# A change to a kernel

A Trainium2 kernel in Tile. Each change is traced through the code before it is run; then its result is given, and at the end why.

## The inputs

From the reference program:

~~~python
D_MODEL = 1024
BATCH = 1
SEQ = 128
DEPTH = 1
DEC_BATCH = 1
DEC_SEQ = 1024
PAST_LEN = 128
GRID_W = 64
N_DIR = 2
RWKV_HEADS = 8
RWKV_HEAD_DIM = 64
RWKV_WIDTH = RWKV_HEADS * RWKV_HEAD_DIM
DECAY_LORA = 64
ICLR_LORA = 64
GATE_LORA = 128
MLSTM_HEADS = 4
MLSTM_HEAD_DIM = 128
MLSTM_WIDTH = MLSTM_HEADS * MLSTM_HEAD_DIM
MLSTM_CHUNK = 64
D_FF = 2816
RMS_EPS = 1e-6
RWKV_GN_EPS = 64e-5
MLSTM_GN_EPS = 1e-5
DECAY_SCALE = 0.606531
RWKV_COLS = 3 * RWKV_WIDTH + N_DIR * DECAY_LORA + N_DIR * ICLR_LORA + GATE_LORA
MLSTM_COLS = 4 * MLSTM_WIDTH + 2 * N_DIR * MLSTM_HEADS
GATE_COLS = 2 * D_MODEL
IN_COLS = RWKV_COLS + MLSTM_COLS + GATE_COLS
kernel_name = 'bidir_rwkv7_mlstm_prefix_dit_step'
_first_inputs = setup_inputs
_narrow_inputs = setup_inputs
~~~

The reference program's inputs, by name, type and shape:

~~~text
x_prompt: float32 [1, 128, 1024]
x_sample: float32 [1, 1024, 1024]
c: float32 [1, 1024]
state_rwkv: float32 [1, 1, 2, 8, 64, 64]
state_mlstm_C: float32 [1, 1, 2, 4, 128, 128]
state_mlstm_n: float32 [1, 1, 2, 4, 128]
state_mlstm_m: float32 [1, 1, 2, 4]
c_ctx: float32 [1024]
ada_w: float32 [1, 1024, 6144]
ada_b: float32 [1, 6144]
norm_g: float32 [1, 4, 1024]
w_in: float32 [1, 1024, 6032]
rwkv_mu: float32 [1, 1920]
rwkv_w0: float32 [1, 2, 512]
rwkv_w_up: float32 [1, 2, 64, 512]
rwkv_a0: float32 [1, 2, 512]
rwkv_a_up: float32 [1, 2, 64, 512]
rwkv_g_up: float32 [1, 128, 512]
rwkv_kk_scale: float32 [1, 512]
rwkv_k_a: float32 [1, 512]
rwkv_r_k: float32 [1, 8, 64]
rwkv_lnx_g: float32 [1, 512]
rwkv_lnx_b: float32 [1, 512]
mlstm_conv: float32 [1, 3, 3, 1024]
mlstm_gate_b: float32 [1, 2, 2, 4]
mlstm_gn_g: float32 [1, 512]
w_branch_rwkv: float32 [1, 512, 1024]
w_branch_mlstm: float32 [1, 512, 1024]
w_out: float32 [1, 1024, 1024]
ffn_up: float32 [1, 1024, 5632]
ffn_conv: float32 [1, 3, 3, 2816]
ffn_conv_b: float32 [1, 2816]
ffn_down: float32 [1, 2816, 1024]
~~~

## The kernel

This version passes the check below. Parts that the changes do not touch are left out, as marked.

~~~python
from contextlib import ExitStack
import numpy as np
import concourse.bass as bass
import concourse.tile as tile
from concourse import mybir
F32 = mybir.dt.float32
F32R = mybir.dt.float32r
AF = mybir.ActivationFunctionType
ALU = mybir.AluOpType
PSUM = bass.MemoryType.PSUM
DRAM = bass.MemoryType.DRAM
T = 1152
NB = 9
G3 = 384
D = 1024
LC = 64
# ... lines 17 to 30 left out
        for j in (-1, 0, 1):
            if i == 0 and j == 0:
                continue
            wt = w(3 * (i + 1) + j + 1)
            r0, r1 = max(0, -i), min(16, 16 - i)
            c0, c1 = max(0, -j), min(64, 64 - j)
            o = out[:, r0:r1, c0:c1]
            v.scalar_tensor_tensor(o, img[:, r0 + i:r1 + i, c0 + j:c1 + j], wt, o, op0=ALU.mult, op1=ALU.add)
            if i == 0:
                o = acc[:, max(0, -j):128 - max(0, j)]
                v.scalar_tensor_tensor(o, raw[:, max(0, j):128 - max(0, -j)], wt, o, op0=ALU.mult, op1=ALU.add)
def tile_kernel(tc, A, O, dbg=None, stop=None):
    with ExitStack() as ctx:
# ... lines 44 to 54 stand in the diff
            return dbg[name]
# ... lines 56 to 70 stand in the diff
    pst = [ExitStack()]
    def banks(**kw):
        pst[0].close()
        pst[0] = ExitStack()
        for nm, n in kw.items():
            rings[nm] = pst[0].enter_context(tc.tile_pool(name=nm, bufs=n, space=PSUM))
    def psg(shape, name="pg"):
        return rings["pg"].tile(shape, F32, tag="pg", name=name)
    def pss(shape, name="ps"):
        return rings["ps"].tile(shape, F32, tag="ps", name=name)
    def psf(shape, name="pf"):
        return rings["pf"].tile(shape, F32, tag="pf", name=name)
    ctx.callback(lambda: pst[0].close())
    banks(pg=3, ps=5)
    def xrows(b):
        return A["x_prompt"][0] if b == 0 else A["x_sample"][0][128 * (b - 1):128 * b]
# ... lines 87 to 92 left out
    bond = dram("bond", [4, 128, T])
    sgdd = dram("sgdd", [128, T])
    yrd = dram("yrd", [4, 128, T])
    qkd = dram("qkd", [NB, 128, 8, 128])
    vmd = dram("vmd", [NB, 128, 4, 128])
    sod = dram("sod", [NB, 128, 4, 128])
    gtd = dram("gtd", [16, T])
    red = dram("red", [2, 36, 2])
    mpd = dram("mpd", [2, 4, NB])
# ... lines 102 to 105 left out
    x1d = dram("x1d", [NB, 128, D])
    wp = pool("wp", 2)
    zsc = ExitStack()
    zst = [pool("zst", 3, zsc)]
    st0 = ExitStack()
    awp = pool("awp", 3, st0)
    xp = pool("xin", 1, st0)
    crp = pool("crp", 1, st0)
    cr = crp.tile([128, 8, 2], F32, name="cr")
    dma(cr[:, :, 0], A["c_ctx"].rearrange("(p k) -> p k", k=8))
    dma(cr[:, :, 1], A["c"][0].rearrange("(p k) -> p k", k=8))
    xts = []
    def load_x(b):
        xt = xp.tile([128, D], F32, name="xt", tag="xt", bufs=NB)
        dma(xt, xrows(b))
        xts.append(xt)
    ident = cst.tile([128, 128], F32, name="ident")
    gp.memset(ident, 0.0)
    gp.affine_select(ident, ident, pattern=[[-1, 128]], compare_op=ALU.not_equal, fill=1.0, base=0,
                     channel_multiplier=1)
    sel = cst.tile([128, 2], F32, name="sel")
    gp.memset(sel, 0.0)
    for j in range(4):
        gp.affine_select(sel, sel, pattern=[[-1, 2]], compare_op=ALU.not_equal, fill=1.0, base=-32 * j,
                         channel_multiplier=1)
    eps6 = cst.tile([128, 1], F32, name="eps6")
    gp.memset(eps6, 1e-6)
    mhalf = cst.tile([128, 8], F32, name="mhalf")
    gp.memset(mhalf, -0.5)
    par = cst.tile([128, 512], F32, name="par")
    off = {}
    prow = pool("prow", 1, st0)
    def load_params(b0, b1, dma_, row):
        rows = {b: row[:, 128 * (b - b0):128 * (b - b0) + 128] for b in range(b0, b1)}
        gp.memset(row[:, 0:128 * (b1 - b0)], 0.0)
        pos = 0
        for item in PARAM_ROWS:
            if item is None:
# ... lines 144 to 146 left out
            ap = A[nm]
# ... lines 148 to 159 left out
        for b in range(b0, b1):
            pt = psg([128, 128], "ptpar")
            pe.transpose(pt, rows[b], ident)
            v.tensor_copy(par[:, 128 * b:128 * b + 128], pt)
    load_params(0, 1, pdma, prow.tile([128, 128], F32, name="prow"))
# ... lines 165 to 168 left out
    gp.memset(ones, 1.0)
    blk = cst.tile([128, 128], F32, name="blk")
    gp.memset(blk, 0.0)
    gp.memset(blk[0:64, 0:64], 1.0)
    gp.memset(blk[64:128, 64:128], 1.0)
    msk = cst.tile([128, 2, 128], F32, name="msk")
    gp.memset(msk, 1.0)
    for h in range(2):
        r = slice(64 * h, 64 * h + 64)
        for d in range(2):
            for inc in range(2):
                sgn = 1 if d == 0 else -1
                gp.affine_select(msk[r, d, 64 * inc:64 * inc + 64], msk[r, d, 64 * inc:64 * inc + 64],
                                 pattern=[[sgn, 64]], compare_op=ALU.is_ge, fill=0.0,
# ... lines 183 to 188 left out
    wa = A["ada_w"][0].rearrange("(p k) n -> p k n", k=8)
    def mod_cols(c0, n, na, aw_, rowpool, ps_):
        rows = []
        for c in range(c0, c0 + n, 512):
# ... lines 193 to 203 left out
            rows.append(row)
        nb = n // 128
        pt = ps_([128, nb, 2], "pmt")
# ... lines 207 to 209 left out
        v.tensor_tensor(modT[:, b0:b0 + nb, :], pt,
                        P("ada_b", b0, nb).unsqueeze(2).to_broadcast([128, nb, 2]), op=ALU.add)
    def ng(i):
        return P("norm_g", 8 * i, 8).unsqueeze(2).to_broadcast([128, 8, 2])
# ... lines 214 to 219 left out
    wa2 = A["ada_w"][0][:, 0:2 * D].rearrange("(p k) (a n) -> p k a n", k=8, a=2)
    def mods1(f):
        aw = awp.tile([128, 8, 2, 128], F32, name="aw")
        dma(aw, wa2[:, :, :, 128 * f:128 * f + 128])
        pm = pss([128, 256], "pmod")
# ... lines 225 to 231 left out
    def mods1b(f, row):
        pt = pss([128, 2, 2], "pmt")
        for j in range(2):
            pe.matmul(pt[:, j, :], row[:, 128 * j:128 * j + 128], sel, start=True, stop=True)
        v.tensor_tensor(modT[:, f:f + 9:8, :], pt, par[:, off["ada_b"] + f:off["ada_b"] + f + 9:8].unsqueeze(2)
                        .to_broadcast([128, 2, 2]), op=ALU.add)
        v.scalar_tensor_tensor(sc1[:, f, :], modT[:, 8 + f, :], 1.0, P("norm_g", f).to_broadcast([128, 2]),
                               op0=ALU.add, op1=ALU.mult)
    def rstd_of(src, dst, eps, n):
        s.activation(dst, src, AF.Sqrt, bias=eps[:src.shape[0]], scale=1.0 / n)
        v.reciprocal(dst, dst)
    ssx = crp.tile([128, NB], F32, name="ssx")
    def norm_x(g):
        g3 = slice(3 * g, 3 * g + 3)
        for b in range(3 * g, 3 * g + 3):
            sq = xp.tile([128, D], F32, name="sq", tag="sq", bufs=2)
            if g == 1:
                v.scalar_tensor_tensor(sq, xts[b], 1.0, xts[b], op0=ALU.mult, op1=ALU.mult,
                                       accum_out=ssx[:, b:b + 1])
# ... lines 251 to 255 left out
    def mod_x(g, fs=range(8)):
        for f in fs:
# ... lines 258 to 263 left out
            for a, b, c in ((0, 1, 0), (1, 3, 1)) if g == 0 else ((0, 3, 1),):
# ... lines 265 to 267 left out
                else:
                    s.activation(hf[:, a:b], pt[:, a:b], AF.Identity, scale=sc1[:, f, c:c + 1],
                                 bias=sh1[:, f, c:c + 1])
# ... lines 271 to 305 left out
        pt = (ps_ or psg)([128, G3])
# ... lines 307 to 363 left out
        for (w2, _), pt in zip(first, pts):
# ... lines 365 to 367 left out
    for (_, ev), pt in zip(first, pts):
# ... lines 369 to 408 left out
    def solve(r, d, e, spare=None):
# ... lines 410 to 416 left out
        X = Xf.rearrange("n (i c) -> n i c", c=32)
# ... lines 418 to 445 left out
    def zm_o(f):
        so = stage()
# ... lines 448 to 451 left out
    def zm_v(f):
# ... lines 453 to 457 left out
        for q in range(3):
            pt = pss([128, 3, 128], "ptvm")
            for j in range(3):
                b = 3 * q + j
                pe.transpose(pt[:, j, :], vf[:, 128 * b:128 * b + 128], ident)
            s.activation(vs[:, G3 * q:G3 * q + G3], pt.rearrange("p a b -> p (a b)"), AF.Copy)
        adma(vmd[:, :, f, :].rearrange("b p t -> p b t"), vs.rearrange("p (b t) -> p b t", t=128))
    def zm_qk(f):
# ... lines 466 to 473 left out
        adma(qkd[:, :, f, :].rearrange("b p t -> p b t"), acc.rearrange("p (b t) -> p b t", t=128))
    def wl_pos(d, g):
        if d == 0:
            return [(slice(6 * g, 6 * g + 6), slice(0, 6), None)]
        if g == 0:
            return [(slice(0, 2), slice(0, 2), -1), (slice(14, 18), slice(2, 6), -1)]
        return [(slice(14 - 6 * g + 0, 20 - 6 * g), slice(0, 6), -1)]
    FILL = [[(zm_o, 0), (zm_qk, 0), (zm_gates, 0), (zm_qk, 1)],
# ... lines 482 to 485 left out
    for p in range(4):
        pc = slice(128 * p, 128 * p + 128)
        wraw = stage()[:, 0:512]
        wup = [pp.tile([128, 4, 128], F32R, name=f"wup{i}", tag=f"wup{i}") for i in range(2)]
        for i, nm in enumerate(("rwkv_w_up", "rwkv_a_up")):
            for h in range(2):
                dma(wraw[64 * h:64 * h + 64, 256 * i:256 * i + 256].rearrange("r (d c) -> r d c", d=2),
                    A[nm][0][:, :, pc].rearrange("d r c -> r d c"))
# ... lines 494 to 503 left out
        sq = pp.tile([128, T], F32, name="sqk", tag="zmisc")
        s.activation(sq, kt, AF.Square, scale=P("rwkv_kk_scale", p))
        for g in range(3):
            gs = slice(G3 * g, G3 * g + G3)
            pt = pss([128, G3], "ptss")
            pe.matmul(pt, blk, sq[:, gs], start=True, stop=True)
# ... lines 510 to 515 left out
        for d in range(2):
# ... lines 517 to 519 left out
            for g in range(3):
                gs = slice(G3 * g, G3 * g + G3)
                pt = pss([128, G3], "ptw")
                for i in range(2):
                    pe.matmul(pt, wup[i][:, d], twd[d][:, gs], start=(i == 0), stop=(i == 1))
                s.activation(cs_[:, gs], pt, AF.Sigmoid, bias=P("rwkv_w0", 4 * d + p))
                pt = pss([128, G3], "pta")
                for i in range(2):
                    pe.matmul(pt, wup[i][:, 2 + d], zad[d][:, gs], start=(i == 0), stop=(i == 1))
                s.activation(at_[:, gs], pt, AF.Sigmoid, bias=P("rwkv_a0", 4 * d + p))
            for g in range(3):
                gs = slice(G3 * g, G3 * g + G3)
                cg = slice(6 * g, 6 * g + 6)
# ... lines 533 to 545 left out
                for n, c, st in wl_pos(d, g):
                    v.tensor_copy(WL[:, n, d, p:p + 1] if st is None else WL[:, n, d, p:p + 1][:, ::st],
# ... lines 548 to 567 left out
                pt = pss([128, 6, LC], "ptA")
                for c in range(6):
                    for h in range(2):
                        hr = slice(64 * h, 64 * h + 64)
                        pe.matmul(pt[hr, c, :], BK[hr, c, 0, :], KR[hr, c, 0, :], start=True, stop=True)
# ... lines 573 to 580 left out
            elif p > 0:
                solve(p - 1, d, gp)
            if d == 0:
                fill = iter(FILL[p])
                fn, f = next(fill)
                fn(f)
        vst = pp.tile([128, NB, 128], F32, name="vst", tag="zmisc")
        for q in range(3):
            pt = pss([128, 3, 128], "ptv")
            for j in range(3):
                b = 3 * q + j
                pe.transpose(pt[:, j, :], vt[:, 128 * b:128 * b + 128], ident)
            s.activation(vst[:, 3 * q:3 * q + 3, :], pt, AF.Copy)
        for h in range(2):
            adma(Vd[h, :, p].rearrange("(b t) c -> t b c", t=128), vst[:, :, 64 * h:64 * h + 64])
        v.scalar_tensor_tensor(kds, rt, P("rwkv_r_k", p), kds, op0=ALU.mult, op1=ALU.mult)
        for g in range(3):
            gs = slice(G3 * g, G3 * g + G3)
            pt = pss([128, G3], "ptbn")
            pe.matmul(pt, blk, kds[:, gs], start=True, stop=True)
            v.tensor_tensor(vt[:, gs], pt, vt[:, gs], op=ALU.mult)
        dma(bond[p], vt)
        for fn, f in fill:
            fn(f)
    stp.close()
    if stop in ("prep", "sol"):
        return
    def zg_groups(fs):
# ... lines 609 to 611 left out
        for i, f in enumerate(fs):
# ... lines 613 to 615 left out
            for g in range(3):
# ... lines 617 to 624 left out
                s.activation(sg[:, G3 * g:G3 * g + G3], pt, AF.Tanh, scale=0.5)
                if g == 2:
                    adma(sgz[f], sg)
                yield
    def fill(n):
        for _ in range(n):
            next(zq, None)
    banks(pg=2, ps=3, pf=3)
    zsc.close()
    zst[0] = pool("zst2", 2, zsc)
    mpc = ExitStack()
    yhp = pool("yh", 1, mpc)
    ysum = yhp.tile([128, NCH, 4, 64], F32, name="ysum", tag="yh")
# ... lines 638 to 646 stand in the diff
        for i in range(2):
# ... lines 648 to 654 stand in the diff
    def new_suv(n):
        suv = cp.tile([128, 2, 2, 2, 4, LC], F32, name="suv", tag="suv", bufs=2)
        for d in range(2):
            c = ORDER[n][d]
            for h in range(2):
                r = slice(64, 128) if h == 0 else slice(0, 64)
                src = Vd[h, c * LC:c * LC + LC].rearrange("t p n -> t (p n)")
# ... lines 662 to 681 stand in the diff
        c = ORDER[n][d]
        q = Front()
        q.KA = cp.tile([128, 4, 2, 128], F32, name="KA", tag="KA", bufs=4)
        for h in range(2):
            hr = slice(64 * h, 64 * h + 64)
            dma(q.KA[hr, :, h, :], KRd[d, c, :, hr].rearrange("p k n -> k p n"))
        q.BK = cp.tile([128, 4, 128], F32, name="BKs", tag="BKs")
        dma(q.BK, BKd[d, c].rearrange("p k n -> k p n"))
        q.TT = TTs[d][n % 2]
        q.AB = ABs[d][n % 2]
        q.XN = cp.tile([128, 4, 32], F32, name="XN", tag="XN", bufs=4)
        xt = Xtd[d].rearrange("(p c h b) (s t) -> p c h b s t", c=NCH, h=2, b=2, s=32)
        xn = Xnd[d].rearrange("(p c h b) (s t) -> p c h b s t", c=NCH, h=2, b=2, s=32)
        f0 = 32 * d
        for h in range(2):
# ... lines 697 to 699 left out
            pdma(q.XN[64 * h + f0:64 * h + f0 + 32], xn[:, c, h, d].rearrange("p s t -> s p t"))
        return q
    def scores(n, d, q):
        f0 = 32 * d
        f1 = 32 - f0
        sc_ = [psf([128, 4, 128], f"psc{h}") for h in range(2)]
        for p, h, hr in HP:
            pe.matmul(sc_[h][:, p, :], q.BK[hr, p, :], q.KA[hr, p, h, :], start=True, stop=True)
        pt = psf([128, 4, 128], "pbk")
        for p in range(4):
            pe.transpose(pt[:, p, :], q.BK[:, p, :], ident)
        q.A0 = cp.tile([128, 4, 32], F32, name="A0", tag="A0")
        for h in range(2):
            hr = slice(64 * h, 64 * h + 64)
            orr = slice(64 - 64 * h, 128 - 64 * h)
            a0 = 64 * h + f0
            s.activation(q.A0[a0:a0 + 32], sc_[h][a0:a0 + 32, :, f1:f1 + 32], AF.Copy)
            v.tensor_tensor(q.KA[orr, :, h, :], sc_[h][orr], msk[orr, d:d + 1, :].to_broadcast([64, 4, 128]),
                            op=ALU.mult)
            v.tensor_tensor(q.AB[hr, :, h, :], sc_[h][hr, :, 64:128],
                            msk[hr, d:d + 1, 64:128].to_broadcast([64, 4, 64]), op=ALU.mult)
        q.BT = cp.tile([128, 4, 128], F32, name="BT", tag="BT", bufs=3)
        s.activation(q.BT, pt, AF.Copy)
    def merge(qs):
        HT = cp.tile([128, 4, 32], F32, name="HT", tag="HT")
        pt = psf([128, 4, 32], "pmh")
# ... lines 726 to 732 left out
        pt = psf([128, 4, 32], "pmt")
# ... lines 734 to 745 left out
    def back(n, qs, suv, suv_next, parts):
        pt = pss([128, 2, 4, LC], "pP")
        for d, q in enumerate(qs):
            for p, h, hr in HP:
                pe.matmul(pt[hr, d, p, :], q.KA[:, p, h, 0:64], suv[:, d, h, 0, p, :], start=True, stop=True)
        Pm = cp.tile([128, 2, 4, LC], F32, name="Pm", tag="Pm", bufs=1)
        s.activation(Pm, pt, AF.Copy, scale=-1.0)
        next(parts)
        pt = pss([128, 2, 4, LC], "pU")
        for d, q in enumerate(qs):
            for p, h, hr in HP:
                pe.matmul(pt[hr, d, p, :], q.TT[:, p, h, :], Pm[:, d, p, :], start=True, stop=True)
        v.tensor_copy(suv[0:64, :, 0, 1], pt[0:64])
        s.activation(suv[64:128, :, 1, 1], pt[64:128], AF.Copy)
        next(parts)
        pn = pss([128, 2, 4, LC], "pN")
        for d, q in enumerate(qs):
            for p, h, hr in HP:
                pe.matmul(pn[hr, d, p, :], q.BT[:, p, 64 * h:64 * h + 64], suv[:, d, h, 1, p, :],
                          start=True, stop=True)
        sn = cp.tile([128, 2, 4, LC], F32, name="sn", tag="sn2", bufs=1)
        for h in range(2):
            hr = slice(64 * h, 64 * h + 64)
            v.tensor_tensor(sn[hr], pn[hr], suv[hr, :, h, 0], op=ALU.add)
            wl = WL[hr, n].unsqueeze(3).to_broadcast([64, 2, 4, LC])
            v.tensor_tensor(sn[hr] if suv_next is None else suv_next[hr, :, h, 0], sn[hr], wl, op=ALU.mult)
        py = pss([128, 2, 4, LC], "pY")
        for d, q in enumerate(qs):
            for p, h, hr in HP:
                pe.matmul(py[hr, d, p, :], q.KA[:, p, h, 64:128], suv[:, d, h, 0, p, :], start=True, stop=False)
                pe.matmul(py[hr, d, p, :], q.AB[:, p, h, :], suv[:, d, h, 1, p, :], start=False, stop=True)
        for d in range(2):
            c = ORDER[n][d]
            if c not in seen:
                s.activation(ysum[:, c], py[:, d], AF.Copy)
                seen.add(c)
            else:
                v.tensor_tensor(ysum[:, c], py[:, d], ysum[:, c], op=ALU.add)
# ... lines 784 to 796 stand in the diff
        bs = slice(128 * b, 128 * b + 128)
# ... lines 798 to 817 stand in the diff
                for h in range(2):
                    hr = slice(64 * h, 64 * h + 64)
                    pe.matmul(pt[hr, p, 64 * c:64 * c + 64], y[hr, 4 * c + p, :], ident[hr, hr],
                              start=True, stop=True)
        yt = rp.tile([128, 4, 128], F32, name="yt", tag="yt")
        for p in range(4):
            s.activation(yt[:, p, :], pt[:, p, :], AF.Identity, scale=P("rwkv_lnx_g", p), bias=P("rwkv_lnx_b", p))
        gp.tensor_tensor(yt, yt, bon, op=ALU.add)
        pgg = psf([128, 4, 128], "pgg")
# ... lines 827 to 835 stand in the diff
        gp.memset(gi, 0.0)
        gp.memset(gf, 0.0)
        for d in range(2):
            for t_, o in ((gi, 0), (gf, 8)):
                dma(t_[64 * d:64 * d + 36], gtd[o + 4 * d:o + 4 * d + 4].rearrange("h (c t) -> (h c) t", t=128))
        yield
        bb = mg.tile([128, 128], F32, name="bb")
        v.scalar_tensor_tensor(bb, gf, -1.0, gf, op0=ALU.mult, op1=ALU.max)
        s.activation(bb, bb, AF.Exp, scale=-1.0)
        s.activation(bb, bb, AF.Ln, bias=ones[:, 0:1])
        lf = gf
        v.scalar_tensor_tensor(lf, gf, 0.0, bb, op0=ALU.min, op1=ALU.subtract)
        gg = gi
        GG = mg.tile([128, 128], F32, name="GG")
        bG = mg.tile([128, 2], F32, name="bG")
        for d in range(2):
            r = slice(64 * d, 64 * d + 64)
# ... lines 853 to 862 left out
        for d in range(2):
            rr = mg.tile([4, NB, 2], F32, name=f"rr{d}")
            dma(rr, red[d].rearrange("(h c) x -> h c x", c=NB))
            rrs.append(rr)
            m0 = mg.tile([4, 1], F32, name=f"m0{d}")
            dma(m0, A["state_mlstm_m"][0, 0, d].unsqueeze(1))
            m0s.append(m0)
        yield
        for d, (rr, m0) in enumerate(zip(rrs, m0s)):
            mm = mg.tile([4, NB + 2], F32, name=f"mm{d}")
            mpv = mg.tile([4, NB], F32, name=f"mpv{d}")
            v.tensor_scalar(mm[:, 0:1], rr[:, 0, 1:2], 0.0, rr[:, 0, 0:1], op0=ALU.max, op1=ALU.add)
            dma(O["s_m"][0, 0, d].unsqueeze(1), mm[:, 0:1])
            gp.memset(mpv[:, 0:1], 0.0)
# ... lines 877 to 885 left out
        mc = mg.tile([128, 1], F32, name="mc")
        gp.memset(mc, 0.0)
        for d in range(2):
            dma(mc[64 * d:64 * d + 36], mpd[d].rearrange("h c -> (h c)").unsqueeze(1))
        yield
        mx = mg.tile([128, 1], F32, name="mx")
# ... lines 892 to 898 left out
        mcs = mg.tile([128, 1], F32, name="mcs")
        v.tensor_scalar(mcs, mc, LSC, None, op0=ALU.add)
        it = lf
        s.activation(it, Ms, AF.Exp, scale=-1.0, bias=mcs)
        dc = mg.tile([128, 1], F32, name="dc")
        v.tensor_tensor(dc, mc, mx, op=ALU.subtract)
        s.activation(dc, dc, AF.Exp)
        for d in range(2):
            r = slice(64 * d, 64 * d + 36)
            dma(Mrd[0, d], Ms[r])
            dma(Mrd[1, d], it[r])
            dma(dcd[d].unsqueeze(1), dc[r])
        yield
        for i, (t_, o) in enumerate(zip((gg, em, gg), gT)):
            pt = psf([128, 128], "pgt")
            pe.transpose(pt, t_, ident)
            if i == 0:
                v.tensor_scalar(o, pt, LSC, None, op0=ALU.add)
                v.tensor_scalar(gg, gg, mx, None, op0=ALU.subtract)
                s.activation(gg, gg, AF.Exp)
            else:
                v.tensor_copy(o, pt)
        dma(decb, dcd.rearrange("d r -> (d r)").unsqueeze(0).to_broadcast([128, 72]))
        yield
# ... lines 923 to 977 stand in the diff
    mp = pool("ms", 2, mpc)
    mf = pool("mf", 2, mpc)
    mbig = mf.tile([128, 2, 128], F32, name="mbig", bufs=1)
    gp.memset(mbig, 0.0)
    for d in range(2):
        sgn = 1 if d == 0 else -1
        gp.affine_select(mbig[:, d], mbig[:, d], pattern=[[sgn, 128]], compare_op=ALU.is_ge, fill=BIG,
                         base=0, channel_multiplier=-sgn)
    if stop == "yr":
# ... lines 987 to 994 stand in the diff
        return t_[:, 64 * d:64 * d + 36].rearrange("p (h c) -> p h c", c=NB)[:, :, c]
    class Chunk:
        pass
    def mload(d, c):
        q = Chunk()
        q.d, q.c = d, c
        q.qk = mp.tile([128, 8, 128], F32, name="qk", tag="qk", bufs=3)
        dma(q.qk, qkd[c])
        q.MI = mp.tile([128, 2, 4, 128], F32, name="MI", tag="MI", bufs=4)
        for x in range(2):
            src = Mrd[x, d].rearrange("(h c) t -> h c t", c=NB)[:, c, :]
            dma(q.MI[:, x], src.unsqueeze(0).to_broadcast([128, 4, 128]))
        return q
# ... lines 1008 to 1014 stand in the diff
        for h in range(4):
            s.activation(dm[:, h, :], dm[:, h, :], AF.Exp, scale=-1.0, bias=cols(gT[0], d, c)[:, h:h + 1])
        if c not in Ss:
            pp_ = psf([128, 4, 128], "pmP")
            for h in range(4):
                pe.matmul(pp_[:, h, :], q.qk[:, 4 + h, :], q.qk[:, h, :], start=True, stop=True)
            Ss[c] = mp.tile([128, 4, 128], F32, name="S", tag="S", bufs=8)
            s.activation(Ss[c], pp_, AF.Copy)
        pk = psf([128, 4, 128], "pmk")
        for h in range(4):
            pe.transpose(pk[:, h, :], q.qk[:, 4 + h, :], ident)
        q.kw = mp.tile([128, 4, 128], F32, name="kw", tag="kw", bufs=2)
# ... lines 1027 to 1029 left out
        gp.tensor_tensor(qi, q.qk[:, 0:4, :], qi, op=ALU.mult)
    def mback(q, CN):
        d, c = q.d, q.c
        CN2 = mp.tile([128, 4, 130], F32, name="CN", tag=f"CN{d}")
        gp.tensor_tensor(CN2[:, :, 0:129], CN[:, :, 0:129],
                         decb[:, 36 * d:36 * d + 36].rearrange("p (h c) -> p h c", c=NB)[:, :, c]
                         .unsqueeze(2).to_broadcast([128, 4, 129]), op=ALU.mult)
        pn = pair("pmN")
        for h in range(4):
            o = pn[:, h // 2, h % 2, 0:129]
            pe.matmul(o, q.MI[:, 0, h, :], q.vx[:, h, 0:129], start=True, stop=False)
            pe.matmul(o, q.MI[:, 1, h, :], CN[:, h, 0:129], start=False, stop=True)
        pc = pair("pmC")
        for h in range(4):
            pe.matmul(pc[:, h // 2, h % 2, 0:129], q.kw[:, h, :], q.vx[:, h, 0:129], start=True, stop=True)
        den = mp.tile([128, 2, 2], F32, name="den", tag="den")
        dn = pn[:, :, :, 128]
# ... lines 1047 to 1067 stand in the diff
        sq = mf.tile([128, 4, 128], F32, name="sqm", tag="sqm")
        va = mf.tile([128, 4], F32, name="va", tag="va")
        for h in range(4):
            s.activation(sq[:, h, :], h3[:, h, :], AF.Square, bias=mu[:, h:h + 1], accum_out=va[:, h:h + 1])
        v.tensor_scalar(va, va, 1.0 / 128, 1e-5, op0=ALU.mult, op1=ALU.add)
        gp.tensor_tensor(va, va, mhalf[:, 0:4], op=ALU.pow)
        for h in range(4):
            v.tensor_scalar(h3[:, h, :], h3[:, h, :], mu[:, h:h + 1], va[:, h:h + 1], op0=ALU.add, op1=ALU.mult)
        so = mf.tile([128, 4, 128], F32, name="som", tag="sqm")
        dma(so, sod[c])
        yield
        pt = psf([128, 4, 128], "pmf")
        for h in range(4):
            pe.transpose(pt[:, h, :], h3[:, h, :], ident)
        for h in range(4):
            v.scalar_tensor_tensor(so[:, h, :], pt[:, h, :], P("mlstm_gn_g", h), so[:, h, :],
# ... lines 1084 to 1134 stand in the diff
        del fins[0:1]
        for m in half:
            next(m)
        if i + 2 < len(SEQ):
            mfront(qs[i + 2])
        fill(1)
# ... lines 1141 to 1154 stand in the diff
        mpc.close()
        return
    mpc.close()
    zsc.close()
    zst[0] = pool("zst3", 3, zsc)
    with tc.tile_pool(name="br", bufs=1) as bp, tc.tile_pool(name="brl", bufs=2) as bl:
        ys = [bp.tile([128, 2, 4, T], F32R, name="y2" + nm) for nm in "mr"][::-1]
        def load_y(y2, src, dma_):
            for k in range(4):
                yt = stage()
                dma_(yt, src[k])
                s.activation(y2[:, 0, k], yt, AF.Copy)
                v.tensor_tensor(y2[:, 1, k], yt, y2[:, 0, k].bitcast(F32), op=ALU.subtract)
        load_y(ys[0], yrd, pdma)
        fill(80)
        load_y(ys[1], ymd, dma)
        banks(pg=5, ps=3)
        wb = (A["w_branch_rwkv"][0], A["w_branch_mlstm"][0])
        for f in range(8):
            w2 = split_w([kp(w[:, 128 * f:128 * f + 128]) for w in wb], 8, 128)
            mod_cols(128 * (16 + 3 * f), 384, 128,
                     lambda: stage()[:, 0:D].rearrange("p (k n) -> p k n", k=8), bl, pss)
            sgs = []
            for i in range(2):
                t_ = bl.tile([128, T], F32, name=f"sg{i}", tag="sg", bufs=3)
                dma(t_, sgz[8 * i + f])
                sgs.append(t_)
            for g in range(3):
                gs = slice(G3 * g, G3 * g + G3)
# ... lines 1184 to 1188 left out
                gp.tensor_tensor(m, m, sgs[1][:, gs], op=ALU.add)
# ... lines 1190 to 1192 left out
    zsc.close()
# ... lines 1194 to 1201 left out
    def modulate(pool, xh, b, scale, shift, AS):
        g, o = divmod(b, 3)
        c = 0 if b == 0 else 1
        for q in range(2):
            pt = pss([128, 4, 128], "ptx")
            for j in range(4):
                f = 4 * q + j
                pe.transpose(pt[:, j, :], xh[:, 128 * f:128 * f + 128], ident)
            hf = pool.tile([128, 4, 128], F32, name="hf", tag="hf")
            for j in range(4):
                f = 4 * q + j
                if b == NB - 1 and j % 2:
                    s.activation(hf[:, j, :], pt[:, j, :], AF.Identity, scale=scale[:, f, c:c + 1],
                                 bias=shift[:, f, c:c + 1])
# ... lines 1216 to 1221 left out
            (v if b == NB - 1 else gp).tensor_tensor(lo, hf, hi.bitcast(F32), op=ALU.subtract)
    def bcast_rows(row, pool, src):
        rows = []
        for c in range(2):
            dst = row(c)
            dg = pool.tile([128, 2, 4, 128], F32, name="dg", tag="wlo", bufs=4)
            for q in range(2):
                pt = psg([128, 4, 128], "pbc")
                v.tensor_tensor(dg[:, q], ident.unsqueeze(1).to_broadcast([128, 4, 128]),
                                src[:, 4 * q:4 * q + 4, c:c + 1].to_broadcast([128, 4, 128]), op=ALU.mult)
                pe.matmul(pt, ones, dg[:, q], start=True, stop=True)
                v.tensor_copy(dst[:, 512 * q:512 * q + 512], pt.rearrange("p a b -> p (a b)"))
            rows.append(dst)
        return rows
    with tc.tile_pool(name="wo", bufs=1) as wop, tc.tile_pool(name="wot", bufs=2) as wt:
        gr = None
        wo2 = [split_w([A["w_out"][0][128 * k:128 * k + 128].unsqueeze(1)], 1, D, wop, f"wo{k}", 1) for k in range(8)]
# ... lines 1239 to 1247 left out
        for blocks in ((0, 1),) + tuple((b,) for b in range(2, NB)):
            pts = {b: [psg([128, 512], "pwo") for q in range(2)] for b in blocks}
            wo_mm(pts, blocks)
            if gr is None:
                gr = bcast_rows(lambda c: wop.tile([128, D], F32, name=f"grow{c}"), wp, g1)
            for b in blocks:
# ... lines 1254 to 1258 left out
                for q in range(2):
                    pt = pts[b][q]
                    s.activation(ob[:, 512 * q:512 * q + 512], pt, AF.Square, accum_out=ss[:, q:q + 1])
# ... lines 1262 to 1268 left out
                s.activation(ob, xt, AF.Square, accum_out=s2)
# ... lines 1270 to 1278 left out
    up, down = A["ffn_up"][0], A["ffn_down"][0]
    NG = 2
    with tc.tile_pool(name="fa", bufs=1) as fa:
        acc = fa.tile([128, NB, D], F32, name="facc")
        with tc.tile_pool(name="ff", bufs=NG + 1) as fp, tc.tile_pool(name="fc", bufs=1) as fc, \
                tc.tile_pool(name="wd", bufs=NG + 1) as wdp:
            uas = {}
            def up_act(i):
                raw = fc.tile([128, T], F32, name="uraw", tag="uraw")
                ua = fc.tile([128, T], F32, name="ua", tag="ua")
                def evac(g, pt):
                    gs = slice(G3 * g, G3 * g + G3)
                    s.activation(raw[:, gs], pt, AF.Copy)
                    s.activation(ua[:, gs], pt, AF.Identity, scale=P("ffn_conv", 22 * 4 + i),
                                 bias=P("ffn_conv_b", i))
# ... lines 1294 to 1297 left out
            def up_val(i):
                ua = uas.pop(i)
                f2 = fp.tile([128, 2, T], F32R, name="f2", tag="f2")
                def evac(g, pt):
                    gs = slice(G3 * g, G3 * g + G3)
# ... lines 1303 to 1307 left out
            def out_norm(b):
                sq = fc.tile([128, D], F32, name="sq3", tag="uraw")
                ss = fa.tile([128, 2], F32, name="ss3", tag="ss3", bufs=3)
                for q in range(2):
                    qs = slice(512 * q, 512 * q + 512)
                    s.activation(sq[:, qs], acc[:, b, qs], AF.Square, accum_out=ss[:, q:q + 1])
                v.tensor_scalar(ss[:, 0:1], ss[:, 0:1], 1.0 / D, 1e-6, op0=ALU.mult, op1=ALU.add)
                s.activation(ss[:, 1:2], ss[:, 1:2], AF.Sqrt, bias=ss[:, 0:1], scale=1.0 / D)
                v.reciprocal(ss[:, 1:2], ss[:, 1:2])
                return ss[:, 1:2]
            def out_sum(b, rs):
                x, y = x3[b // 3][:, b % 3, :], x3[b // 3][:, 3 + b % 3, :]
                out = O["y_prompt"][0] if b == 0 else O["y_sample"][0][128 * (b - 1):128 * b]
                for q in range(2):
                    qs = slice(512 * q, 512 * q + 512)
                    v.scalar_tensor_tensor(x[:, qs], y[:, qs], rs, x[:, qs], op0=ALU.mult, op1=ALU.add)
                    if b == NB - 1:
                        dma(out[:, qs], x[:, qs])
                if b < NB - 1:
# ... lines 1327 to 1329 left out
            for g0 in range(0, NFB, NG):
                fs, wds = [], []
                for i in range(g0, g0 + NG):
                    fs.append(up_val(i))
                    wds.append(split_w([down[128 * i:128 * i + 128].unsqueeze(1)], 1, D, wdp, "wd", NG + 1))
# ... lines 1335 to 1347 left out
                for b in range(NB):
                    bs = slice(128 * b, 128 * b + 128)
# ... lines 1350 to 1371 left out
_OUTS = [("y_prompt", (1, 128, 1024)), ("y_sample", (1, 1024, 1024)), ("s_rwkv", (1, 1, 2, 8, 64, 64)),
         ("s_C", (1, 1, 2, 4, 128, 128)), ("s_n", (1, 1, 2, 4, 128)), ("s_m", (1, 1, 2, 4))]
def kernel(**inputs):
# ... lines 1375 to 1377 left out
    arrays, A = {}, {}
    for name in _INS:
        a = np.ascontiguousarray(inputs[name])
        arrays[f"in_{name}"] = a
        A[name] = nc.dram_tensor(f"in_{name}", a.shape, mybir.dt.from_np(a.dtype), kind="ExternalInput").ap()
    O = {n: nc.dram_tensor(n, sh, F32, kind="ExternalOutput").ap() for n, sh in _OUTS}
# ... lines 1384 to 1387 left out
~~~

## The check

Each version is built for the chip and then run in the instruction-level simulator with its race detector on. The run must end, and the outputs must be finite and agree with the reference within bounds. A version can fail by a data race, a semaphore race, a deadlock, NaN or inf, wrong values, a read of memory that it has not written, or a refusal by the build. The simulator fills memory that was never written with NaN and refuses most reads of bytes that still belong to an earlier tile. Tile gives a tile its slot at its first write; tiles of one tag take their slots in the order in which the code first writes them, while other ready work may be reordered; a deadlock over slots is found when the kernel is built.

## Change 1, to the kernel above

~~~diff
--- before.py
+++ after.py
@@ -44,11 +44,23 @@
         _body(tc, ctx, A, O, dbg or {}, stop)
 def _body(tc, ctx, A, O, dbg, stop):
     nc = tc.nc
-    v, s, gp = nc.vector, nc.scalar, nc.gpsimd
-    dma = nc.sync.dma_start
-    pdma = nc.gpsimd.dma_start
-    adma = nc.scalar.dma_start
-    wdma = nc.scalar.dma_start
+    class Ordered:
+        def __init__(self, eng):
+            self.eng, self.on = eng, False
+        def __getattr__(self, name):
+            f = getattr(self.eng, name)
+            def call(*a, **k):
+                i = f(*a, **k)
+                return tc.keep_in_program_order(i) if self.on else i
+            return call
+    v, s, gp, pe, sy = (Ordered(e) for e in (nc.vector, nc.scalar, nc.gpsimd, nc.tensor, nc.sync))
+    dma, pdma, adma, wdma = sy.dma_start, gp.dma_start, s.dma_start, s.dma_start
+    def pinned(it):
+        for e in (v, s, gp, sy):
+            e.on = True
+        next(it)
+        for e in (v, s, gp, sy):
+            e.on = False
     dpool = ctx.enter_context(tc.tile_pool(name="dram", bufs=1, space=DRAM))
     def dram(name, shape):
         if name in dbg:
@@ -56,15 +68,6 @@
         return dpool.tile(list(shape), F32, name=name)
     def pool(name, bufs, stack=None):
         return (stack or ctx).enter_context(tc.tile_pool(name=name, bufs=bufs))
-    class Ordered:
-        on = False
-        def matmul(self, *a, **k):
-            return self.keep(nc.tensor.matmul(*a, **k))
-        def transpose(self, *a, **k):
-            return self.keep(nc.tensor.transpose(*a, **k))
-        def keep(self, i):
-            return tc.keep_in_program_order(i) if self.on else i
-    pe = Ordered()
     cst = pool("cst", 1)
     actp = pool("actp", 1)
     rings = {}
@@ -638,9 +641,9 @@
     mk = pool("mk", 1, mpc)
     gT = [mk.tile([128, 128], F32, name=f"gT{i}") for i in range(3)]
     decb = mk.tile([128, 72], F32, name="decb")
-    rpc = ExitStack()
-    rp = pool("rpost", 1, rpc)
-    ysp = pool("ysp", 1, rpc)
+    rp = pool("rpost", 1, mpc)
+    cpc = ExitStack()
+    ysp = pool("ysp", 1, cpc)
     TTs = [[ysp.tile([128, 4, 2, LC], F32, name=f"TT{d}{i}") for i in range(2)] for d in range(2)]
     ABs = [[ysp.tile([128, 4, 2, LC], F32, name=f"AB{d}{i}") for i in range(2)] for d in range(2)]
     for d in range(2):
@@ -648,7 +651,7 @@
             v.memset(TTs[d][i], 0.0)
             for h in range(2):
                 gp.memset(ABs[d][i][64 - 64 * h:128 - 64 * h, :, h, :], 0.0)
-    cp = pool("scan", 2, rpc)
+    cp = pool("scan", 2, cpc)
     seen = set()
     ORDER = [(0, 1), (1, 0)] + [(2 + i, 17 - i) for i in range(16)]
     HP = [(p, h, slice(64 * h, 64 * h + 64)) for p in range(4) for h in range(2)]
@@ -662,20 +665,23 @@
                 pdma(suv[r, d, h].rearrange("t x p n -> t x (p n)"),
                      src.unsqueeze(1).to_broadcast([64, 2, 4 * LC]))
         return suv
-    def init_state(latent, suv):
-        if not latent:
+    def state_load():
+        st = rp.tile([128, 2, 4, 64], F32, name="st0", tag="yt")
+        for d in range(2):
+            dma(st[:, d], A["state_rwkv"][0, 0, d].rearrange("(p h) i j -> (h i) p j", h=2))
+        return st
+    def init_state(st, suv):
+        if st is None:
             for h in range(2):
                 gp.memset(suv[64 * h:64 * h + 64, :, h, 0], 0.0)
             return
+        pt = pss([128, 2, 4, 64], "pst")
         for d in range(2):
-            st = cp.tile([128, 4, 64], F32, name="st0", tag="sn2", bufs=1)
-            dma(st, A["state_rwkv"][0, 0, d].rearrange("(p h) i j -> (h i) p j", h=2))
-            pt = pss([128, 4, 64], "pst")
             for p, h, hr in HP:
-                pe.matmul(pt[hr, p, :], st[hr, p, :], ident[hr, hr], start=True, stop=True)
-            for h in range(2):
-                hr = slice(64 * h, 64 * h + 64)
-                v.tensor_copy(suv[hr, d, h, 0], pt[hr])
+                pe.matmul(pt[hr, d, p, :], st[hr, d, p, :], ident[hr, hr], start=True, stop=True)
+        for h in range(2):
+            hr = slice(64 * h, 64 * h + 64)
+            v.tensor_copy(suv[hr, :, h, 0], pt[hr])
     class Front:
         pass
     def loads(n, d):
@@ -784,13 +790,14 @@
         next(parts)
         return sn
     def finish_ctx(sn):
+        pt = pss([128, 2, 4, 64], "pfs")
         for d in range(2):
-            pt = pss([128, 4, 64], "pfs")
             for p, h, hr in HP:
-                pe.matmul(pt[hr, p, :], sn[hr, d, p, :], ident[hr, hr], start=True, stop=True)
-            so = cp.tile([128, 4, 64], F32, name="so", tag="sn2", bufs=1)
-            v.tensor_copy(so, pt)
-            dma(O["s_rwkv"][0, 0, d].rearrange("(p h) i j -> (h i) p j", h=2), so)
+                pe.matmul(pt[hr, d, p, :], sn[hr, d, p, :], ident[hr, hr], start=True, stop=True)
+        so = rp.tile([128, 2, 4, 64], F32, name="so", tag="yt")
+        v.tensor_copy(so, pt)
+        for d in range(2):
+            dma(O["s_rwkv"][0, 0, d].rearrange("(p h) i j -> (h i) p j", h=2), so[:, d])
     gup = rp.tile([128, 512], F32, name="gup", bufs=1)
     dma(gup, A["rwkv_g_up"][0])
     def rpost(b):
@@ -798,20 +805,20 @@
         y = ysum[:, 2 * b:2 * b + 2].rearrange("t c p n -> t (c p) n")
         sgd = rp.tile([128, 128], F32, name="sgd2", tag="sgd2", bufs=2)
         dma(sgd, sgdd[:, bs])
-        bon = rp.tile([128, 4, 128], F32, name="bon", tag="bon")
-        dma(bon, bond[:, :, bs].rearrange("p c t -> c p t"))
         mu = rp.tile([128, 8], F32, name="ymu", tag="ymu", bufs=2)
         v.tensor_reduce(mu, y, axis=mybir.AxisListType.X, op=ALU.add)
         v.tensor_scalar(mu, mu, -1.0 / 64, None, op0=ALU.mult)
-        sq = rp.tile([128, 64], F32, name="sqy", tag="sqy")
+        v.tensor_tensor(y, y, mu.unsqueeze(2).to_broadcast([128, 8, 64]), op=ALU.add)
+        sq = rp.tile([128, 8, 64], F32, name="sqy", tag="bon")
+        s.activation(sq, y, AF.Square)
         va = rp.tile([128, 8], F32, name="yva", tag="yva", bufs=2)
-        for i in range(8):
-            s.activation(sq, y[:, i], AF.Square, bias=mu[:, i:i + 1], accum_out=va[:, i:i + 1])
+        v.tensor_reduce(va, sq, axis=mybir.AxisListType.X, op=ALU.add)
         v.tensor_scalar(va, va, 1.0 / 64, 64e-5, op0=ALU.mult, op1=ALU.add)
         gp.tensor_tensor(va, va, mhalf, op=ALU.pow)
-        for i in range(8):
-            v.tensor_scalar(y[:, i], y[:, i], mu[:, i:i + 1], va[:, i:i + 1], op0=ALU.add, op1=ALU.mult)
+        v.tensor_tensor(y, y, va.unsqueeze(2).to_broadcast([128, 8, 64]), op=ALU.mult)
         yield
+        bon = rp.tile([128, 4, 128], F32, name="bon", tag="bon")
+        pdma(bon, bond[:, :, bs].rearrange("p c t -> c p t"))
         pt = psf([128, 4, 128], "pgt")
         for c in range(2):
             for p in range(4):
@@ -827,9 +834,9 @@
         for p in range(4):
             pe.matmul(pgg[:, p, :], gup[:, 128 * p:128 * p + 128], sgd, start=True, stop=True)
         v.tensor_tensor(yt, pgg, yt, op=ALU.mult)
-        dma(yrd[:, :, bs].rearrange("p c t -> c p t"), yt)
+        pdma(yrd[:, :, bs].rearrange("p c t -> c p t"), yt)
         yield
-    mg = pool("mg", 1, rpc)
+    mg = pool("mg", 1, cpc)
     def gates():
         gi = mg.tile([128, 128], F32, name="gi")
         gf = mg.tile([128, 128], F32, name="gf")
@@ -923,55 +930,52 @@
     def between(n):
         if n + 1 == len(ORDER):
             for i in range(3):
-                if i == 1 and posts:
-                    next(posts.pop())
+                if due:
+                    due.pop(0)()
                 fill(2)
                 yield
             return
         qs = fr[n + 1]
         for d in range(2):
             scores(n + 1, d, qs[d])
-            if d == 1 and posts:
-                next(posts.pop())
             yield
         m = merge(qs)
         next(m)
+        if due:
+            due.pop(0)()
         fill(2)
         next(m)
         yield
     POST = {1: 0, 11: 4, 12: 5, 13: 3, 14: 6, 15: 2, 16: 7}
     zq = zg_groups(list(range(NZ0, 16)))
+    st0 = state_load()
     fr = {n: [loads(n, d) for d in range(2)] for n in range(2)}
     for d in range(2):
         scores(0, d, fr[0][d])
     for _ in merge(fr[0]):
         pass
     suv = new_suv(0)
-    init_state(False, suv)
-    gate = gates()
-    posts = []
+    init_state(None, suv)
+    gate, posts, due = gates(), [], []
     pe.on = True
     for n in range(len(ORDER)):
-        nxt = None if n in (1, len(ORDER) - 1) else new_suv(n + 1)
+        nxt = None if n + 1 == len(ORDER) else new_suv(n + 1)
+        if n == 1:
+            init_state(st0, nxt)
         if n > 0 and n + 1 < len(ORDER):
             fr[n + 1] = [loads(n + 1, d) for d in range(2)]
-        sn = back(n, fr.pop(n), suv, nxt, between(n))
+        sn = back(n, fr.pop(n), suv, None if n == 1 else nxt, between(n))
+        suv = nxt
         if n == 1:
-            finish_ctx(sn)
-            nxt = new_suv(n + 1)
-            init_state(True, nxt)
-        suv = nxt
-        if 2 < n < 9:
-            next(gate)
+            due.append(lambda sn=sn: finish_ctx(sn))
+        due += [lambda r=r: next(r) for r in posts]
+        posts = []
         if n in POST:
             posts.append(rpost(POST[n]))
-            next(posts[-1])
-    for b in (1, 8):
-        r = rpost(b)
-        next(r)
-        fill(2)
-        next(r)
-    rpc.close()
+            next(posts[0])
+        if 2 < n < 9:
+            pinned(gate)
+    cpc.close()
     if stop == "scan":
         mpc.close()
         return
@@ -987,8 +991,15 @@
         mpc.close()
         return
     banks(pg=2, ps=2, pf=2)
-    hsum = yhp.tile([128, NB, 4, 128], F32, name="hsum", tag="yh")
+    h0 = mp.tile([128, 4, 128], F32, name="h0", tag="h0", bufs=1)
+    hsum = []
     seen, Ss = set(), {}
+    def hs_of(c):
+        if c == 0:
+            return h0
+        if not hsum:
+            hsum.append(yhp.tile([128, NB - 1, 4, 128], F32, name="hsum", tag="yh"))
+        return hsum[0][:, c - 1]
     def pair(name):
         return pss([128, 2, 512], name)[:, :, 0:260].rearrange("p q (j n) -> p q j n", n=130)
     def cols(t_, d, c):
@@ -1008,7 +1019,7 @@
     def mfront(q):
         d, c = q.d, q.c
         dm, qi = q.MI[:, 0], q.MI[:, 1]
-        q.vx = mp.tile([128, 4, 130], F32, name="vx", tag="vx", bufs=3)
+        q.vx = mp.tile([128, 4, 130], F32, name="vx", tag="vx", bufs=2)
         dma(q.vx[:, :, 0:128], vmd[c])
         gp.memset(q.vx[:, :, 128:129], 1.0)
         gp.tensor_tensor(dm, dm, mbig[:, d:d + 1, :].to_broadcast([128, 4, 128]), op=ALU.add)
@@ -1047,21 +1058,22 @@
         v.tensor_tensor(den, dn, cols(gT[1], d, c).rearrange("p (q j) -> p q j", j=2), op=ALU.max)
         v.scalar_tensor_tensor(den, dn, -1.0, den, op0=ALU.mult, op1=ALU.max)
         v.reciprocal(den, den)
-        hs = hsum[:, c].rearrange("p (q j) n -> p q j n", j=2)
+        hs = hs_of(c).rearrange("p (q j) n -> p q j n", j=2)
         if c not in seen:
             for h in range(4):
                 s.activation(hs[:, h // 2, h % 2, :], pn[:, h // 2, h % 2, 0:128], AF.Copy,
                              scale=den[:, h // 2, h % 2:h % 2 + 1])
             seen.add(c)
         else:
-            ht = mp.tile([128, 2, 2, 128], F32, name="ht", tag="ht", bufs=1)
-            v.tensor_tensor(ht, pn[:, :, :, 0:128], den.unsqueeze(3).to_broadcast([128, 2, 2, 128]), op=ALU.mult)
-            gp.tensor_tensor(hs, hs, ht, op=ALU.add)
+            for h in range(4):
+                o = hs[:, h // 2, h % 2, :]
+                v.scalar_tensor_tensor(o, pn[:, h // 2, h % 2, 0:128], den[:, h // 2, h % 2:h % 2 + 1], o,
+                                       op0=ALU.mult, op1=ALU.add)
         C4 = CN2.rearrange("p (q j) n -> p q j n", j=2)[:, :, :, 0:129]
         v.tensor_tensor(C4, pc[:, :, :, 0:129], C4, op=ALU.add)
         return CN2
     def mfinish(c):
-        h3 = hsum[:, c]
+        h3 = hs_of(c)
         mu = mf.tile([128, 4], F32, name="mu", tag="mu")
         v.tensor_reduce(mu, h3, axis=mybir.AxisListType.X, op=ALU.add)
         v.tensor_scalar(mu, mu, -1.0 / 128, None, op0=ALU.mult)
@@ -1084,51 +1096,57 @@
                                    op0=ALU.mult, op1=ALU.mult)
         dma(ymd[:, :, 128 * c:128 * c + 128].rearrange("h p t -> p h t"), so)
         yield
-    def state(latent):
-        CNs = []
-        for d in range(2):
-            CN = mp.tile([128, 4, 130], F32, name="CN", tag=f"CN{d}")
-            if not latent:
-                gp.memset(CN, 0.0)
-            else:
-                cn = mf.tile([128, 4, 128], F32, name="cn0", tag="sqm")
-                dma(cn, A["state_mlstm_C"][0, 0, d].rearrange("h v k -> v h k"))
-                nr = mf.tile([4, 128], F32, name="nr0", tag="nr0")
-                dma(nr, A["state_mlstm_n"][0, 0, d])
-                pt = psf([128, 4, 128], "pmi")
-                for h in range(4):
-                    pe.transpose(pt[:, h, :], cn[:, h, :], ident)
-                v.tensor_copy(CN[:, :, 0:128], pt)
-                pt = psf([128, 4], "pmi2")
-                pe.transpose(pt, nr, ident[0:4, 0:4])
-                v.tensor_copy(CN[:, :, 128], pt)
-            CNs.append(CN)
-        return CNs
-    def states_out(CNs):
-        for d in range(2):
-            pt = psf([128, 4, 128], "pmo")
-            for h in range(4):
-                pe.transpose(pt[:, h, :], CNs[d][:, h, 0:128], ident)
-            co = mf.tile([128, 4, 128], F32, name="co", tag="sqm")
-            v.tensor_copy(co, pt)
-            dma(O["s_C"][0, 0, d].rearrange("h v k -> v h k"), co)
-            pt = psf([4, 128], "pmo2")
-            pe.transpose(pt, CNs[d][:, :, 128], ident)
-            no = mf.tile([4, 128], F32, name="no", tag="nr0")
-            v.tensor_copy(no, pt)
-            dma(O["s_n"][0, 0, d], no)
+    def state(d, cn=None, nr=None):
+        CN = mp.tile([128, 4, 130], F32, name="CN", tag=f"CN{d}")
+        if cn is None:
+            gp.memset(CN, 0.0)
+            return CN
+        pt = psf([128, 4, 128], "pmi")
+        for h in range(4):
+            pe.transpose(pt[:, h, :], cn[:, h, :], ident)
+        v.tensor_copy(CN[:, :, 0:128], pt)
+        pt = psf([128, 4], "pmi2")
+        pe.transpose(pt, nr, ident[0:4, 0:4])
+        v.tensor_copy(CN[:, :, 128], pt)
+        return CN
+    def state_loads(d):
+        cn = mf.tile([128, 4, 128], F32, name="cn0", tag="sqm")
+        dma(cn, A["state_mlstm_C"][0, 0, d].rearrange("h v k -> v h k"))
+        nr = mf.tile([4, 128], F32, name="nr0", tag="nr0")
+        dma(nr, A["state_mlstm_n"][0, 0, d])
+        return cn, nr
+    def state_out(d, CN):
+        pt = psf([128, 4, 128], "pmo")
+        for h in range(4):
+            pe.transpose(pt[:, h, :], CN[:, h, 0:128], ident)
+        co = mf.tile([128, 4, 128], F32, name="co", tag="sqm")
+        v.tensor_copy(co, pt)
+        dma(O["s_C"][0, 0, d].rearrange("h v k -> v h k"), co)
+        pt = psf([4, 128], "pmo2")
+        pe.transpose(pt, CN[:, :, 128], ident)
+        no = mf.tile([4, 128], F32, name="no", tag="nr0")
+        v.tensor_copy(no, pt)
+        dma(O["s_n"][0, 0, d], no)
     MORD = [(0, 0)] + [(1 + i, 8 - i) for i in range(8)]
     SEQ = [(d, cc[d]) for cc in MORD for d in range(2)]
-    CNs = state(False)
+    CNs = [state(d) for d in range(2)]
     qs = [mload(*dc) for dc in SEQ[0:3]]
+    sts = [state_loads(d) for d in range(2)]
+    rps = [rpost(b) for b in (1, 8)]
+    next(rps[0])
     for q in qs[0:2]:
         mfront(q)
+    next(rps[1])
+    fill(2)
     fins, half = [], []
     for i, (d, c) in enumerate(SEQ):
         if i + 3 < len(SEQ):
             qs.append(mload(*SEQ[i + 3]))
         done = c in seen
         CNs[d] = mback(qs[i], CNs[d])
+        if i < 2:
+            next(rps[i])
+            sts[d] = state(d, *sts[d])
         for m in half:
             next(m)
         half = fins[0:1]
@@ -1141,14 +1159,14 @@
         if done:
             fins.append(mfinish(c))
         if i == 1:
-            states_out(CNs)
-            CNs = state(True)
-            fill(2)
+            for e in range(2):
+                state_out(e, CNs[e])
+            CNs = sts
     for m in half:
         next(m)
     for m in fins:
         next(m)
-        fill(4)
+        fill(2)
         next(m)
     pe.on = False
     if stop == "ym":
~~~

### Trace

1. The diff, in order.
- Engine wrappers: one `Ordered` class replaces the PE-only one; `pinned` switches ordering on for v, s, gp and sy around one `next`.
- Pools: `rp` moves to `mpc`; `ysp`, `cp` and `mg` go on `cpc`.
- `state_load` and `init_state`: one [128,2,4,64] tile under tag `yt`, one PSUM tile `pst`.
- `finish_ctx`: one PSUM tile `pfs`, `so` under tag `yt`, queued in `due`.
- `rpost`: centring in place, `sq` under tag `bon`, `bon` loaded in the second half by `pdma`.
- `between` and main loop: second halves of `rpost` go through `posts`, then `due`.
- mLSTM: `h0` plus a late `hsum`, `vx` bufs 3 to 2, `ht` removed, state loads and outs split per direction, blocks 1 and 8 of `rpost` moved here.

2. Wrappers. `dma = sy.dma_start` goes once through `__getattr__`, and the returned `call` reads `self.on` at each call, so `pinned` does affect DMAs issued through the stored names. `eng` and `on` are instance attributes, so no recursion arises. `gates` is still advanced for n = 3..8, six times, as before.

3. Is `st0` filled before it is read? `st0 = state_load()` writes both `st[:, d]` by DMA before the loop, and `init_state(st0, nxt)` reads it at n=1. The PSUM tile is 2·4·64·4 = 2048 bytes, exactly one bank. Every matmul there is a single start/stop group, so clearing the bank's written-bits under an earlier output loses no data. `suv` has 2 slots: at n=1, tile 2 takes tile 0's slot, whose readers are all in back(0). This closes.

4. Does deferring `finish_ctx` past the next `sn` make a cycle? `sn` has `tag="sn2", bufs=1`. The closure queued at n=1 runs in between(2)'s third step, which is back(2)'s last `next(parts)`, after sn(2) is written in the code. So sn(2)'s first write waits for the `pfs` matmuls that read sn(1). Those stand in PE order behind back(2)'s P, U, N, Y, scores(3) and the first part of merge(3). The ps ring has 3 slots: pP, pU, pN, then pY in pP's, then pfs in pU's. pP is freed by the `Pm` copy and pU by the `suv` copies; neither needs sn(2). pN alone stays held until sn(2) is written. The first PE consumer of sn(2)'s product is back(3)'s P, later than pfs. No cycle is visible, and VectorE is not pinned here.

5. Tag `yt` with one slot: st0, then `so` (n=2), then yt of rpost(0) (n=3). Each is consumed before the next first write. Tag `bon`: the `sq` of a block is reduced within the first half; `bon` is written and read within the second half. For n=12 and 13 the order is sq(5), bon(4), sq(3), bon(5), each closed before the next. In-place centring makes the variance the mean of squares of centred y, so the arithmetic is equivalent.

6. Does every queued second half run? The lines, in order inside iteration n, are `back(..., between(n))`, which pops `due`, then `due += [lambda r=r: next(r) for r in posts]`, `posts = []`, and then `posts.append(rpost(POST[n]))` with `next(posts[0])`. A block started at n therefore enters `due` after back(n+1) and is popped in back(n+2) at the earliest.
- n=1: due=[finish_ctx], posts=[block 0].
- n=2: pops finish_ctx; due=[0].
- n=3: pops block 0. Complete.
- n=11: posts=[4]. n=12: nothing to pop; due=[4], posts=[5].
- n=13: pops 4; due=[5], posts=[3].
- n=14: pops 5; due=[3], posts=[6].
- n=15: pops 3; due=[6], posts=[2].
- n=16: pops 6; due=[2], posts=[7].
- n=17: between(17) has three chances, `if due: due.pop(0)()`; i=0 pops 2, and i=1 and i=2 find `due` empty. After back(17): due=[7]; 17 is not in `POST`. The loop ends.

7. Is `due` drained afterwards? The next line is `cpc.close()`. The mLSTM part creates `rps = [rpost(b) for b in (1, 8)]` and advances only those. No printed line after the loop names `due` or `posts`, and this region is covered by the diff and the printed lines without a gap up to `pe.on = False`. The old code popped block 7 inside between(17) at i == 1; that pop went with the change. So block 7 runs only its first half: mean, variance, scaling of y. Its store `pdma(yrd[:, :, bs]..., yt)` is never issued.

8. Who else writes those bytes? `yrd = dram("yrd", [4, 128, T])` has its own DRAM tile, and the only printed store to it is in `rpost`. Blocks finished: 0, 4, 5, 3, 6, 2, then 1 and 8. Columns 7·128 = 896 to 1023 stay unwritten. Later `load_y(ys[0], yrd, pdma)` runs `dma_(yt, src[k])` over all 1152 columns, then `s.activation(y2[:, 0, k], yt, AF.Copy)`. Unwritten memory holds NaN, so tokens 896 to 1023 of `yrd` hold NaN at this load.

9. Could the abandoned generator stall the build earlier? Its `sgd` tile (tag `sgd2`, 2 slots) has a write and no reader; its release follows the DMA. rpost(8)'s load can take that slot. Its y is part of `ysum`, whose last accessors are the second halves of blocks 1 and 8 at i=0 and i=1.

10. `hsum` shares tag `yh` with `ysum` on one slot. SEQ starts (0,0), (1,0), so c=0 goes to `h0`, and `hsum` is first written at i=2, after `next(rps[1])` at i=1. The index `c - 1` covers 0..7 of 8. This closes.

11. mLSTM rings. vx with 2 slots: q0 and q1 before the loop, q2 after mback(0). The CN tag has 2 slots per direction: initial, CN2, latent state in the initial's slot after mback, then the next CN2 after state_out at i=1. The two `cn0` occupy both sqm slots and are read at i=0 and i=1 before `co`. No cycle. The new `scalar_tensor_tensor` reads one PSUM tensor, a pointer scalar and an SBUF tensor, within the Trainium skill's PSUM rule of one PSUM tensor input for VectorE.

12. Space: `rp` now lives through the mLSTM part at roughly 7 KiB more plus `h0` 2 KiB, against about 4 KiB saved by vx and ht. The totals of `cst` and `actp` are left out, so no sum can be formed.

13. Weighing. The missing second half of block 7 is certain on every schedule. What it yields is a load of DRAM columns nobody wrote; the memory holds NaN, so the expected first sign is NaN at the copy into `y2` or in y_sample. Labelling by cause, as an unwritten read, is the nearest alternative; a build refusal over space or slots is possible but unsupported by the printed lines. The forecast is a failure by NaN.

Verdict before the run: it produces NaN or inf (chance of passing: 3 in 100).

### Result

The version produced NaN or inf.

~~~text
NonfiniteError: yrd_77 has 16384 nan elements, 11.11111111111111%
~~~

## Trying a fix

Steps 6 to 8 found this fault. The 16384 NaN elements of `yrd_77` are one [128, 128] block of one `src[k]`, and 16384 of 128·1152 is the printed 11.11%: block 7's columns 896 to 1023. A repair must see that block 7's second half runs; the one tried here runs the closure left in `due`.

~~~diff
--- before.py
+++ after.py
@@ -976,4 +976,6 @@
         if 2 < n < 9:
             pinned(gate)
+    for step in due:
+        step()
     cpc.close()
     if stop == "scan":
~~~

After the loop `due` holds only block 7 and `posts` is empty, so the drain issues its missing store and `yrd` gets all nine blocks. Its `bon` and `yt` tiles follow block 2's, whose second half ran in between(17), and blocks 1 and 8 then find freed `sgd2` slots. The `pf` ring of 3 still stands. What remains is a race or wrong values later, in the rewritten mLSTM part, that the NaN may have hidden. Chance of passing: 87 in 100.

The patched version passed the check.

The run confirms that the one drained closure completes `yrd` and that the forecast's later faults did not show; the patched version was not run on a chip. The patch cures the fault and keeps the change. It does not restore the place inside between(17) that the change took away: block 7's second half is issued behind back(17)'s matmuls, which `pe` keeps in program order.

## Why change 1 failed

A closure queued at the end of iteration n runs in back(n+1) at the earliest, so work that passes through both `posts` and `due` needs two iterations after its start, or a drain. The rule comes from the order of the loop's own lines. Before the change, `next(posts.pop())` at i == 1 in between(17) protected block 7. On a chip the failing version would compute from whatever the DRAM held in those columns.

The trace in hindsight. The forecast of NaN was right, by the right cause. Step 6 decided it by counting `due` to n=17; steps 7 and 8 followed it to the missing store.

Step 5, "For n=12 and 13 the order is sq(5), bon(4), sq(3), bon(5)": bon(5) falls in n=14, since block 5 is popped there.

Step 7, "covered by the diff and the printed lines without a gap": lines 1027 to 1029, in `mfront`, are left out. The result settles that they drain nothing in time.

Step 13's "expected first sign is NaN at the copy into `y2` or in y_sample" came too late: the message names the `yrd` tensor itself.

The doubt over a build refusal for space or slots is settled, since the failing version was built and ran; step 12 rested on left-out totals.

To carry over. When deferred work moves from direct calls to a queue, trace the last items to the loop's end: check in which iteration each is queued and popped, and that something drains what remains.
